# A change to a kernel

A Trainium2 kernel in raw Bass. Each change is traced through the code before it is run; then its result is given, and at the end why.

## The inputs

From the reference program:

~~~python
D_MODEL = 1024
BATCH = 1
SEQ = 256
DEPTH = 1
DEC_BATCH = 8
DEC_SEQ = 8
PAST_LEN = 2048
PAGE_SIZE = 128
MIX_WIDTH = D_MODEL
MOBA_HEADS = 8
MOBA_HEAD_DIM = 64
D_MOBA = MOBA_HEADS * MOBA_HEAD_DIM
MOBA_BLOCK = 256
MOBA_TOPK = 3
Q_BLOCK = 32
ROPE_THETA = 500000.0
ROPE_DIMS = MOBA_HEAD_DIM // 4
GLA_HEADS = 4
GLA_DK = 64
GLA_DV = 128
D_GLA_K = GLA_HEADS * GLA_DK
D_GLA = GLA_HEADS * GLA_DV
GLA_GATE_RANK = 16
GLA_GATE_NORM = 16.0
GLA_CHUNK = 64
D_FF = 2816
N_SUBLAYERS = 3
ALPHA = (2.0 * DEPTH) ** 0.25
BETA = (8.0 * DEPTH) ** -0.25
LN_EPS = 1e-5
RMS_EPS = 1e-6
MIX_COLS = (D_MOBA, D_MOBA, D_MOBA, D_GLA_K, D_GLA_K, D_GLA, D_GLA, GLA_GATE_RANK)
MIX_SPLITS = tuple(int(s) for s in np.cumsum(MIX_COLS)[:-1])
D_MIX_IN = int(sum(MIX_COLS))
kernel_name = 'hybrid_moba_gla_macaron_step'
_drawn_inputs = setup_inputs
def setup_inputs(seed: int = 0) -> dict:
    key = jax.random.key(seed)
    ks = jax.random.split(key, 21)
    n_pages = PAST_LEN // PAGE_SIZE
    n_phys = (DEC_BATCH * n_pages * 5) // 4
    def nrm(k, shape, scale):
        return jax.random.normal(k, shape, jnp.float32) * scale
    page_table = jax.random.permutation(ks[5], n_phys)[:DEC_BATCH * n_pages]
    page_table = page_table.reshape(DEC_BATCH, n_pages).astype(jnp.int32)
    return {
        'x_prompt': nrm(ks[0], (BATCH, SEQ, D_MODEL), 1.0),
        'x_sample': nrm(ks[1], (DEC_BATCH, DEC_SEQ, D_MODEL), 1.0),
        'cache_k': nrm(ks[2], (DEPTH, n_phys, PAGE_SIZE, MOBA_HEADS, MOBA_HEAD_DIM), 1.0),
        'cache_v': nrm(ks[3], (DEPTH, n_phys, PAGE_SIZE, MOBA_HEADS, MOBA_HEAD_DIM), 1.0),
        'state_gla': nrm(ks[4], (DEPTH, DEC_BATCH, GLA_HEADS, GLA_DK, GLA_DV), 1.0),
        'page_table': page_table,
        'c_prompt': nrm(ks[6], (BATCH, D_MODEL), 1.0),
        'c_sample': nrm(ks[7], (DEC_BATCH, D_MODEL), 1.0),
        'w_ada': nrm(ks[8], (DEPTH, D_MODEL, 3 * N_SUBLAYERS * D_MODEL), 0.5 * D_MODEL ** -0.5),
        'b_ada': nrm(ks[9], (DEPTH, 3 * N_SUBLAYERS * D_MODEL), 0.01),
        'ln_g': 1.0 + nrm(ks[10], (DEPTH, N_SUBLAYERS, D_MODEL), 0.01),
        'ln_b': nrm(ks[11], (DEPTH, N_SUBLAYERS, D_MODEL), 0.01),
        'w_ffn1_in': nrm(ks[12], (DEPTH, D_MODEL, 2 * D_FF), D_MODEL ** -0.5),
        'w_ffn1_out': nrm(ks[13], (DEPTH, D_FF, D_MODEL), BETA * D_FF ** -0.5),
        'w_mix_in': nrm(ks[14], (DEPTH, D_MODEL, D_MIX_IN), D_MODEL ** -0.5),
        'w_gk_up': nrm(ks[15], (DEPTH, GLA_GATE_RANK, D_GLA_K), GLA_GATE_RANK ** -0.5),
        'b_gk': nrm(ks[16], (DEPTH, D_GLA_K), 0.1),
        'gla_norm_g': 1.0 + nrm(ks[17], (DEPTH, GLA_DV), 0.01),
        'w_mix_out': nrm(ks[18], (DEPTH, MIX_WIDTH, D_MODEL), BETA * MIX_WIDTH ** -0.5),
        'w_ffn2_in': nrm(ks[19], (DEPTH, D_MODEL, 2 * D_FF), D_MODEL ** -0.5),
        'w_ffn2_out': nrm(ks[20], (DEPTH, D_FF, D_MODEL), BETA * D_FF ** -0.5),
    }
def setup_inputs(seed=0):
    import zlib
    import numpy as np
    out = dict(_drawn_inputs(seed))
    spreads = {}
    factors = {'ln_g': 3.106, 'gla_norm_g': 200.0, 'cache_v': 15.89, 'ln_b': 5.512, 'cache_k': 4.979}
    for name, (base, spread) in spreads.items():
        noise = np.random.default_rng([zlib.crc32(name.encode()), seed]).standard_normal(out[name].shape)
        drawn = base * np.exp(spread * noise) if base else spread * noise
        out[name] = __import__('jax').numpy.asarray(drawn.astype(out[name].dtype))
    for name, factor in factors.items():
        out[name] = (out[name] * factor).astype(out[name].dtype)
    return out
~~~

## The kernel

This version passes the check below. Parts that the changes do not touch are left out, as marked.

~~~python
from contextlib import ExitStack
import numpy as np
import concourse.bass as bass
from concourse import mybir
F32 = mybir.dt.float32
F32R = mybir.dt.float32r
I32 = mybir.dt.int32
ALU = mybir.AluOpType
ACT = mybir.ActivationFunctionType
X_AXIS = mybir.AxisListType.X
P = 128
D = 1024
KT = D // P
S = 256
NB, T = 8, 8
NS = NB * T
N = S + NS
# ... lines 18 to 20 left out
H, HD = 8, 64
HP = H // 2
# ... lines 23 to 44 left out
NCH = 24
SLOT = 2048
R = 4
A1, F1, O1, A2, MI, MO, F2, O2, END = 0, 8, 52, 68, 74, 86, 90, 112, 128
# ... lines 49 to 52 left out
READ = {"F1": 1, "O1": 23, "MI": 31, "MO": 43, "F2": 47, "O2": 69}
# ... lines 54 to 62 left out
def is_ada(n):
    return n < F1 or (F1 <= n < O1 and (n - F1) % 2 == 1) or A2 <= n < MI
# ... lines 65 to 101 left out
        fills += [("kd", 0), ("kd", 1)]
    if k == 15:
        fills += [("sp",)]
    return fills
def key_fills(i, j):
    return [("k", i, j, bi, p) for bi in range(2) for p in range(4)]
# ... lines 108 to 116 stand in the diff
GAPS[8] += [("nv", t) for t in range(3)]
GAPS[10] += [("nvg", t) for t in range(3)]
FILLS = [key for gap in GAPS for key in gap]
IN_MI = len(FILLS)
AT_POINT = {x: x - 4 for x in range(4, 11)} | {x: x + 1 for x in range(11, 19)}
def point_fills(x):
# ... lines 123 to 150 left out
FILL_AT = {key: n for n, key in enumerate(FILLS)}
# ... lines 152 to 155 left out
def place_groups():
    queue, last, buf, before = [(RING_AT[MI] + x) % R for x in range(R)] + [IN_C, IN_H, IN_P], {}, [], []
# ... lines 158 to 170 left out
BANK[FILL_AT[("pick", NPAIR - 1)]] = 7
# ... lines 172 to 187 left out
def dve_through(n):
    return n + 1 - act_through(n)
def v_index(i, bi, g):
    return 8 * i + 4 * bi + g
def shape_constants():
    p = np.arange(P)
    parts = {}
    parts["ident"] = np.eye(P)
# ... lines 196 to 209 stand in the diff
    ang = (pos[None, :] * inv.astype(np.float32)[:, None]).astype(np.float32)
# ... lines 211 to 217 stand in the diff
    parts["reset"] = reset
    q = p[:, None]
    c1 = np.where(np.arange(P)[None] <= q, 0.0, NEG)
    c2 = np.where(np.arange(S)[None] <= q + P, 0.0, NEG)
    parts["causal"] = np.concatenate([c1, c2], 1)
    c_, bi_, hh_, t_ = p // 32, p // 16 % 2, p // 8 % 2, p % 8
    own = np.full((P, NPAIR, NS), NEG)
# ... lines 225 to 228 left out
    parts["own"] = own.reshape(P, -1)
    f = np.arange(4 * HD)[None]
    parts["diag"] = ((f // P == bi_[:, None]) & (f // HD % 2 == hh_[:, None])).astype(float)
    f = np.arange(HP * 2 * T)[None]
    parts["sel"] = ((f // 16 == c_[:, None]) & (f // 8 % 2 == bi_[:, None]) & (f % 8 == t_[:, None])).astype(float)
    tie = (np.arange(NBLK)[None, :] < np.arange(NBLK)[:, None]).astype(float)
    parts["tie"] = np.broadcast_to(tie.reshape(1, -1), (P, NBLK * NBLK))
    j, i = p[:, None], p[None, :]
    masks = [(j // 8 == i // 8) & (j <= i)]
    for hf in (8, 16, 32, 64):
        masks.append((j // (2 * hf) == i // (2 * hf)) & (j // hf % 2 == 0) & (i // hf % 2 == 1))
    parts["gmask"] = np.stack(masks, 1).reshape(P, -1).astype(float)
    parts["bmask"] = (np.arange(NB)[None] == q // T).astype(float)
    at, out = {}, []
    w = 0
    for name, a in parts.items():
        at[name] = (w, w + a.shape[1])
        w += a.shape[1]
        out.append(a)
    return at, np.ascontiguousarray(np.concatenate(out, 1).astype(np.float32))
CAT, CTAB = shape_constants()
# ... lines 250 to 257 left out
def layer_kernel(nc, a, o):
    ctx = ExitStack()
    with ctx:
        def sb(name, shape, dt=F32, where=ctx):
            return where.enter_context(nc.sbuf_tensor(name, shape, dt))
        def sem(name):
            return ctx.enter_context(nc.semaphore(name))
        cst = sb("cst", [P, CTAB.shape[1]])
        def C(name, rows=P):
            lo, hi = CAT[name]
            return cst[0:rows, lo:hi]
# ... lines 269 to 273 left out
        kT = sb("kT", [P, 2, HP, 512])
# ... lines 275 to 295 left out
        zsum = sb("zsum", [P, N])
        rstd = sb("rstd", [P, N])
        eb_kept = sb("eb_kept", [P, 2 * NS])
        sg = sb("sg", [P, 2, N])
        hf = sb("hf", [P, 2, N])
# ... lines 301 to 306 left out
        Qz = sb("Qz", [P, NB, HP, 32])
        knew = sb("knew", [P, HP, NS])
        vnew = sb("vnew", [P, H * HD])
# ... lines 310 to 323 left out
        with ExitStack() as mixer:
            M = sb("M", [P, NCH, N], F32, mixer)
# ... lines 326 to 341 left out
        def raw_view(n):
            if n == MO:
                return M[:, :, :].rearrange("p c n -> p (c n)")[:, 0:SLOT]
            if A2 <= n < A2 + 2:
                return (in_hh, in_hl)[n - A2][:, :]
            return W[:, 0:SLOT] if n == MO + 1 else raw[:, RING_AT[n] % R, :]
        def landing(n):
# ... lines 349 to 355 stand in the diff
        def page_at(b, j):
            if b == IN_H:
                half = (pages_h, pages_l)[j // 2][:, HP:KT, :].rearrange("p c n -> p (c n)")
                return half[:, 512 * (j % 2):512 * (j % 2) + 512]
            if b == IN_M:
                return M[:, :, :].rearrange("p c n -> p (c n)")[:, 512 * j:512 * j + 512]
            if b == IN_W:
                return W[:, 512 * j:512 * j + 512]
            if b == IN_C:
                half = (used_up, M[:, CVG:CVG + 4, :].rearrange("p c n -> p (c n)"))[j // 2]
                return half[:, 512 * (j % 2):512 * (j % 2) + 512]
# ... lines 367 to 372 stand in the diff
            return B[BANK[FILL_AT[key]]][:, :]
        taken = [0]
        def cut(w):
            taken[0] += w
            assert taken[0] <= WORK
            return W[:, taken[0] - w:taken[0]]
# ... lines 379 to 389 left out
        att01 = M[:, CV:CV + 4, :].rearrange("p c n -> p (c n)")[:, 0:512].rearrange("p (h i) -> p h i", h=GH)
# ... lines 391 to 393 left out
        gtmp = M[:, CQG:CQG + 4, :].rearrange("p c n -> p (c n)")
        gsq = [sg[:, 0, :], hf[:, 0, :], sg[:, 1, :], hf[:, 1, :]]
        prob_own, PT_own, om = arow[:, 0, 0:P], arow[:, 0, P:2 * P], arow[:, 1, :]
        qgT, kgT, ggT = M[:, CQG:CQG + 2, :], M[:, CKG:CKG + 2, :], M[:, CGG:CGG + 4, :]
# ... lines 398 to 402 left out
        own_mask = C("own").rearrange("p (i s) -> p i s", i=NPAIR)
        tie_mask = C("tie").rearrange("p (n m) -> p n m", n=NBLK)
        gmask = C("gmask").rearrange("p (l i) -> p l i", l=5)
# ... lines 406 to 414 left out
        act_step, dve_step, pool_step = sem("act_step"), sem("dve_step"), sem("pool_step")
        c_sig, c_silu, c_T, c_ready, c_zero = sem("c_sig"), sem("c_silu"), sem("c_T"), sem("c_ready"), sem("c_zero")
        prm_T, x_T, x_copied = sem("prm_T"), sem("x_T"), sem("x_copied")
        out_read = sem("out_read")
        ada_row, ada_comb, ada_sum = sem("ada_row"), sem("ada_comb"), sem("ada_sum")
        hs_ready, h_ready, hh_ready, hl_ready = sem("hs_ready"), sem("h_ready"), sem("hh_ready"), sem("hl_ready")
        hs_scaled, hs_mult = sem("hs_scaled"), sem("hs_mult")
        sig_ready, g_ready = sem("sig_ready"), sem("g_ready")
        z_ready, zsum_ready = sem("z_ready"), sem("zsum_ready")
# ... lines 424 to 429 stand in the diff
        g_abs, g_ln, g_D, g_e, g_qk = sem("g_abs"), sem("g_ln"), sem("g_D"), sem("g_e"), sem("g_qk")
        g_eb, kd_diff, g_kd, kd_ready, att_ready = (sem("g_eb"), sem("kd_diff"), sem("g_kd"), sem("kd_ready"),
                                                    sem("att_ready"))
        go_sq, go_r, go_o, go_hi, go_done = sem("go_sq"), sem("go_r"), sem("go_o"), sem("go_hi"), sem("go_done")
        rows_zero, s_rows = sem("rows_zero"), sem("affine_rows_landed")
        z_turned, moments, y_root, y_rstd = sem("z_turned"), sem("moments"), sem("y_root"), sem("y_rstd")
# ... lines 436 to 438 left out
        tp_filled, tp_act, tp_dve = sem("tp_filled"), sem("tp_act"), sem("tp_dve")
# ... lines 440 to 469 left out
        def _(sp):
# ... lines 471 to 475 left out
            def wait_used(n):
                kind, i, g, bi = PAGE_GROUPS[n]
                if kind == "k":
                    sp.wait_ge(tp_filled, FILL_AT[("k", i, g, bi, 3)] + 1)
                else:
                    sp.wait_ge(v_used, v_index(i, bi, g) + 1)
            def wait_free(t):
# ... lines 483 to 485 left out
                elif n == MO:
                    wait_used(LAST_GROUP[IN_M])
                elif n == MO + 1:
                    wait_used(LAST_GROUP[IN_W])
                elif MO + 2 <= n < F2 + 2:
                    wait_used(LAST_GROUP[RING_AT[n] % R])
                elif n >= R:
# ... lines 493 to 531 left out
            def load_pages(n):
# ... lines 533 to 541 left out
                elif b == IN_H or b == IN_P:
                    sp.wait_ge(used, MI + 12)
                elif b == IN_C:
                    sp.wait_ge(roped, 8)
                    sp.wait_ge(tp_filled, FILL_AT[("nvg", 2)] + 1)
                elif b == IN_M:
                    sp.wait_ge(tp_filled, FILL_AT[("ps", 7)] + 1)
                elif b == IN_W:
                    sp.wait_ge(stored, 4 * 16)
                    sp.wait_ge(tp_filled, FILL_AT[("go", 3)] + 1)
                else:
                    sp.wait_ge(lo_ready, split_through(MI + 8 + (b - RING_AT[MI]) % R))
# ... lines 554 to 567 left out
            for i in range(11):
# ... lines 569 to 572 left out
                if i == 1:
                    sp.dma_start(cst[:, EARLY:], a["ctab"][:, EARLY:]).then_inc(s_cst, 16)
# ... lines 575 to 620 left out
        def _(pe):
# ... lines 622 to 667 left out
            def early_slot(k):
                t = At(MO + k)
                vh, vl = split_view(wh, t.n0, "wide"), split_view(wl, t.n0, "wide")
                parts = [(c, 0, N) for c in range(HP, KT)] + [(c, 0, S) for c in range(HP)]
# ... lines 672 to 726 left out
            def hidden_out(base, read, hidden_before, between):
                pe.wait_ge(g_ready, hidden_before + 11)
                for i in range(4):
                    for j in range(4):
                        if j % 2 == 0:
                            pe.wait_ge(out_read, i * 2 + (read + j // 2 - 1))
# ... lines 733 to 739 left out
            def norm_mean(s):
# ... lines 741 to 747 left out
                pe.matmul(MEAN, C("mean"), Z[:, KT - 1, :], start=False, stop=True).then_inc(mean_ready, 1)
# ... lines 749 to 795 left out
            pe.wait_ge(out_read, 1)
# ... lines 797 to 811 left out
            for i in range(11):
                for j in range(2):
                    pe.wait_ge(out_read, i * 2 + (READ["F1"] + j - 1))
# ... lines 815 to 832 left out
            pe.wait_ge(out_read, READ["MI"])
            def turn_bank(key):
                n, m = FILL_AT[key], BEFORE[FILL_AT[key]]
                if m is not None:
                    if on_act(FILLS[m]):
                        pe.wait_ge(tp_act, act_through(m))
                    else:
                        pe.wait_ge(tp_dve, dve_through(m))
                return tb(key)
            def wait_act(key):
                pe.wait_ge(tp_act, act_through(FILL_AT[key]))
            def wait_dve(key):
                pe.wait_ge(tp_dve, dve_through(FILL_AT[key]))
# ... lines 846 to 849 left out
            def turn_keys(i, j, bi):
                at = wait_pages(("k", i, j, bi))
                for p in range(4):
# ... lines 853 to 855 left out
                    m.then_inc(tp_filled, 1)
# ... lines 857 to 866 left out
            def own_scores(i):
# ... lines 868 to 872 left out
                m.then_inc(tp_filled, 1)
            def turn_probs(i):
                for q in range(5):
# ... lines 876 to 883 left out
                    m.then_inc(tp_filled, 1)
# ... lines 885 to 905 left out
            def pick_heads(i):
# ... lines 907 to 911 left out
                m.then_inc(tp_filled, 1)
            def prompt_scores(h):
# ... lines 914 to 917 left out
                pe.matmul(bank[:, P:3 * P], q[:, P:S], k_[:, 0:S], start=True, stop=True).then_inc(tp_filled, 1)
            def turn_prompt(h):
# ... lines 920 to 923 left out
                m.then_inc(tp_filled, 1)
            def prompt_values(c):
                bank = turn_bank(("po", c))
                wait_act(("pt", 2 * c + 1))
                for hh in range(2):
                    o_ = bank[HD * hh:HD * hh + HD, :]
                    vs, pT = slice((2 * c + hh) * HD, (2 * c + hh + 1) * HD), ppT[hh]
# ... lines 931 to 933 left out
                m.then_inc(tp_filled, 1)
            def level(lv):
                pe.wait_ge(g_qk, lv + 1)
                banks = [turn_bank(("ga", lv, odd)) for odd in range(2)]
                tiles = (0, 1) if lv < 5 else (0,)
                for t in tiles:
                    t0 = TILES[t][0]
                    i0 = t0 if lv < 5 else P
                    for h in range(GH):
# ... lines 943 to 946 left out
                        if t == tiles[-1] and h >= 2:
                            m.then_inc(tp_filled, 1)
                if lv == 0:
                    banks = [turn_bank(("ga2", odd)) for odd in range(2)]
                    for h in range(GH):
# ... lines 952 to 954 left out
                        if h >= 2:
                            m.then_inc(tp_filled, 1)
            def gla_out(c):
                heads = (2 * c, 2 * c + 1)
                outs = [turn_bank(("go", h)) for h in heads]
# ... lines 960 to 968 left out
                for b in range(NB):
                    bs = slice(S + T * b, S + T * (b + 1))
                    for out, h in zip(outs, heads):
                        rows = slice(GK * (h % 2), GK * (h % 2) + GK)
                        m = pe.matmul(out[:, bs], st[rows, b, c, :], tQ[rows, c, bs], start=False, stop=(b == NB - 1))
                        if b == NB - 1:
                            m.then_inc(tp_filled, 1)
            def group_mean(h):
                bank = turn_bank(("gm", h))
                pe.wait_ge(go_sq, h + 1)
                pe.matmul(bank[:, 0:N], C("gmean"), gsq[h], start=True, stop=True).then_inc(tp_filled, 1)
            def turn_kd():
                bank = turn_bank(("kd", 0))
# ... lines 982 to 986 left out
                m.then_inc(tp_filled, 1)
                bank = turn_bank(("kd", 1))
                for c in range(GP):
                    m = pe.transpose(bank[0:NS, c * P:(c + 1) * P], tK[:, c, S:N], ident)
                m.then_inc(tp_filled, 1)
            def state_prompt():
                bank = turn_bank(("sp",))
# ... lines 994 to 1001 left out
                m.then_inc(tp_filled, 1)
            def state_products(pair):
                bank = B[4 + pair]
                pe.wait_ge(km_ready, 2 * pair + 2)
                if pair < 3:
                    pe.wait_ge(out_read, READ["MO"] + (2 if pair == 0 else 3))
# ... lines 1008 to 1039 left out
            def first_of_mixer():
                t = At(MI)
# ... lines 1042 to 1044 left out
                rg = turn_bank(("rg",))
# ... lines 1046 to 1050 left out
                    m = pe.matmul(rg[0:RANK, 0:N], wrgl[:, k, :], Hh[:, k, :], start=False, stop=(k == KT - 1))
                m.then_inc(tp_filled, 1)
                low_pieces(t, "wide", 0)
            def gates_up():
                wait_act(("rg",))
                pe.wait_ge(mod_ready, 1)
# ... lines 1057 to 1066 stand in the diff
                    for x in range(4):
                        m = pe.transpose(bank[0:tn, x * P:(x + 1) * P], M[:, base + x, t0:t0 + tn], ident)
                    m.then_inc(tp_filled, 1)
            def gap(n):
                if n == 0:
# ... lines 1072 to 1080 stand in the diff
                if n >= 6:
                    level(n - 6)
                if n == 8:
                    pe.wait_ge(out_read, READ["MI"] + 8)
                    turn_back("nv", CV)
                if n == 10:
                    pe.wait_ge(out_read, READ["MI"] + 10)
# ... lines 1088 to 1090 left out
            for n in range(1, 12):
                pe.wait_ge(out_read, READ["MI"] + n - 1)
                pair_slot(At(MI + n), "wide", 2 * (n % 2))
                gap(n)
            pe.wait_ge(out_read, READ["MI"] + 12)
# ... lines 1096 to 1117 left out
            for i in range(NPAIR):
# ... lines 1119 to 1151 left out
                for j in range(4):
# ... lines 1153 to 1157 left out
                    if i == NPAIR - 1 and j == EARLY_SLOT[0]:
                        pe.wait_ge(go_done, 1)
                        wait_dve(("po", HP - 1))
# ... lines 1161 to 1177 left out
            pe.wait_ge(out_read, READ["MO"] + 1)
# ... lines 1179 to 1186 left out
            pe.wait_ge(out_read, READ["F2"])
# ... lines 1188 to 1194 left out
            for i in range(5):
                for j in range(4):
                    pe.wait_ge(out_read, i * 4 + (READ["F2"] + j + 1))
# ... lines 1198 to 1204 left out
            for i in range(4):
                for j in range(4):
                    if j % 2 == 0:
                        pe.wait_ge(out_read, i * 2 + (READ["O2"] + j // 2 - 1))
# ... lines 1209 to 1216 left out
        def _(act):
# ... lines 1218 to 1241 left out
            def norm_squares(s):
                act_(root_probe[:, :], C("eps"), ACT.Sqrt).then_inc(act_step, 1)
# ... lines 1244 to 1247 left out
            def norm_root(s):
                act.wait_ge(sq_used, 4 * s + 4)
                act_(rstd[:, :], VAR, ACT.Sqrt, bias=C("eps")).then_inc(std_ready, 1)
            act.dma_start(crow[0:1, :], a["c_prompt"]).then_inc(s_c, 16)
            act.dma_start(crow[1:NC, :], a["c_sample"]).then_inc(s_c, 16)
            act.dma_start(cst[:, 0:EARLY], a["ctab"][:, 0:EARLY]).then_inc(s_early, 16)
# ... lines 1254 to 1282 left out
            for i in range(11):
                for j in range(2):
                    act.wait_ge(used, F1 + 4 * i + 2 * j + 1)
                    act.wait_ge(out_read, i * 2 + (READ["F1"] + j - 1))
                    act_(sg[:, j, :], B[2 * j][:, 0:N], ACT.Sigmoid).then_inc(sig_ready, 1)
# ... lines 1288 to 1304 left out
            def wait_fill(key):
                act.wait_ge(tp_filled, FILL_AT[key] + 1)
            def keys_act(i, j, bi):
                for p in range(4):
                    key = ("k", i, j, bi, p)
                    if on_act(key):
# ... lines 1311 to 1313 left out
                        else:
                            act.wait_ge(used, MI + 12)
# ... lines 1316 to 1340 left out
            def out_high(i):
                wait_fill(("pick", i))
                act_(Hh[:, 0:HP, S + 2 * T * i:S + 2 * T * (i + 1)],
                     tb(("pick", i))[:, 0:HP * 2 * T].rearrange("p (c s) -> p c s", c=HP)).then_inc(o_hi, 1)
# ... lines 1345 to 1350 left out
            def prompt_high(c):
                wait_fill(("po", c))
                act_(Hh[:, c, 0:S], tb(("po", c))[:, 0:S]).then_inc(po_hi, 1)
            def prompt_turned(h):
# ... lines 1355 to 1357 left out
                act_(ppT[h % 2], tb(("pt", h))[:, 0:3 * P]).then_inc(tp_act, 1)
# ... lines 1359 to 1366 left out
            def mix(k):
# ... lines 1368 to 1380 left out
                if k in (13, 14):
                    for h in (2 * (k - 13), 2 * (k - 13) + 1):
                        wait_fill(("go", h))
                        act_(gsq[h], tb(("go", h))[:, 0:N], ACT.Square).then_inc(go_sq, 1)
                if k == 14:
                    act.wait_ge(stored, 4 * 16)
                    wait_fill(("kd", 0))
                    act_(kdn[:, 0:2, :], tb(("kd", 0)).rearrange("p (t f) -> p t f", t=2)).then_inc(tp_act, 1)
                    wait_fill(("kd", 1))
                    act_(kdn[0:NS, 2, :], tb(("kd", 1))[0:NS, 0:256]).then_inc(tp_act, 1)
# ... lines 1391 to 1394 left out
                if k == 15:
                    act.wait_ge(tp_dve, dve_through(FILL_AT[("gm", GH - 1)]))
                    step(act_(gv, gv, ACT.Ln))
                    act_(gv, gv, ACT.Exp, scale=-0.5).then_inc(go_r, 1)
                if k == 18:
                    act.wait_ge(go_o, 1)
                    act.wait_ge(v_used, v_index(2, 0, 3) + 1)
                    act_(Hh[:, HP:KT, :].rearrange("p c n -> p (c n)"), gtmp).then_inc(go_hi, 1)
            def turned_back(name, dst):
                for t, (_, tn) in enumerate(TILES):
                    wait_fill((name, t))
                    if name == "nv" and t == 2:
                        act_(vnew[0:NS, :], tb((name, t))[0:NS, :]).then_inc(new_ready, 1)
                    act_(dst[0:tn, t, :], tb((name, t))[0:tn, :]).then_inc(tp_act, 1)
            for n in range(12):
                act.wait_ge(used, MI + n + 1)
                c, b0 = 2 * MI_TILES[n], 2 * (n % 2)
                if n < 10:
                    act_(M[:, c, :], B[b0][:, 0:N]).then_inc(act_step, 1)
                    step.k += 1
                    act_(M[:, c + 1, :], B[b0 + 1][:, 0:N]).then_inc(out_read, 1)
                    high(At(MI + n + 2))
                else:
                    for h in range(2):
                        act_(M[:, c + h, :], B[b0 + h][:, 0:N], ACT.Sigmoid).then_inc(mi_sig, 1)
                if n == 0:
                    wait_fill(("rg",))
                    act_(hf[0:RANK, 0, :], tb(("rg",))[0:RANK, 0:N]).then_inc(tp_act, 1)
# ... lines 1423 to 1428 left out
                if n == 4:
                    act.wait_ge(roped, 4)
# ... lines 1431 to 1438 left out
                if n == 5:
                    act.wait_ge(roped, 8)
                    act_(knew[:, :, :], M[:, CK:CK + HP, S:N]).then_inc(new_ready, 1)
# ... lines 1442 to 1449 left out
            for odd in range(2):
                wait_fill(("ga", 5, odd))
                act_(att01.rearrange("p (h two) i -> p two h i", two=2)[:, odd],
                     tb(("ga", 5, odd))[:, 0:2 * P].rearrange("p (h i) -> p h i", h=GP)).then_inc(tp_act, 1)
# ... lines 1454 to 1516 left out
            act.wait_ge(tp_act, act_through(FILL_AT[("kd", 1)]))
# ... lines 1518 to 1529 left out
            for k in range(2):
                act.wait_ge(used, F2 + k + 1)
                act_(sg[:, k, :], B[2 * k][:, 0:N], ACT.Sigmoid).then_inc(sig_ready, 1)
                high(At(F2 + k + 2))
            for i in range(5):
                for j in range(4):
                    act.wait_ge(used, At(F2 + 2 + j, i, 4)(lambda m: m + 1))
                    act.wait_ge(out_read, i * 4 + (READ["F2"] + j + 1))
                    act_(sg[:, j % 2, :], B[2 * (j % 2)][:, 0:N], ACT.Sigmoid).then_inc(sig_ready, 1)
# ... lines 1539 to 1544 left out
            act_(token_shift[:, 0:1], C("eps"), ACT.Sqrt).then_inc(act_step, 1)
            act.wait_ge(moments, 1)
            act_(token_rstd[:, :], token_mv[:, :, 1], ACT.Sqrt, bias=C("eps")).then_inc(y_root, 1)
# ... lines 1548 to 1554 left out
        def _(dve):
# ... lines 1556 to 1566 left out
            def strip_sum(unit):
# ... lines 1568 to 1576 left out
                dve.tensor_reduce(mod[:, 4 * pair:4 * pair + 4, :], src, X_AXIS, ALU.add).then_inc(ada_sum, 1)
# ... lines 1578 to 1608 left out
            def sample_shift(s, lo, hi):
                ds = (scaled if s else Z)[:, lo:hi, S:N].rearrange("p k (b t) -> p k b t", b=NB)
                dve.wait_ge(hs_mult, 2 * s + 1 + (1 if lo else 0))
                dve.tensor_tensor(ds, ds, samples(3 * s)[:, lo:hi], ALU.add).then_inc(hs_ready, 1)
# ... lines 1613 to 1677 left out
            def residual(k, bank, g, last, done):
# ... lines 1679 to 1690 left out
                if last:
                    m.then_inc(out_read, 1)
                    dve.wait_ge(out_read, done)
# ... lines 1694 to 1697 left out
            def norm(s):
# ... lines 1699 to 1703 left out
                for j in (2, 3):
                    dve.wait_ge(sq_ready, 4 * s + j + 1)
                    dve.tensor_tensor(sq[:, j, 0, :], sq[:, j, 0, :], sq[:, j, 1, :], ALU.add).then_inc(sq_sum, 1)
# ... lines 1707 to 1709 left out
            def hidden(k, j, read):
                step(dve.tensor_tensor(hf[:, j, :], sg[:, j, :], B[2 * j][:, 0:N], ALU.mult))
                dve.tensor_tensor(hf[:, j, :], hf[:, j, :], B[2 * j + 1][:, 0:N], ALU.mult).then_inc(out_read, 1)
                dve.wait_ge(out_read, read)
# ... lines 1714 to 1718 left out
                dve.tensor_tensor(gl, hf[:, j, :], f32(gh), ALU.subtract).then_inc(g_ready, 1)
# ... lines 1720 to 1723 left out
            dve.tensor_copy(prmT[:, :], B[1][:, 0:NPRM]).then_inc(out_read, 1)
            dve.wait_ge(out_read, 1)
# ... lines 1726 to 1773 left out
            def wait_fill(key):
                dve.wait_ge(tp_filled, FILL_AT[key] + 1)
            def wait_act(key):
                dve.wait_ge(tp_act, act_through(FILL_AT[key]))
            def keys_dve(i, j, bi):
                for p in range(4):
                    key = ("k", i, j, bi, p)
                    if not on_act(key):
# ... lines 1782 to 1784 left out
                        dve.tensor_copy(kT[:, bi, :, p * P:(p + 1) * P], tb(key).rearrange("p (c s) -> p c s", c=HP)
                                        ).then_inc(tp_dve, 1)
            def block_values(i, j):
                dve.wait_ge(s_out, 2 * (4 * i + j) + 2)
                src = B[j % 2][:, :].rearrange("p (n k) -> p n k", n=2)
                dve.tensor_reduce(gate[:, 2 * j:2 * j + 2], src, X_AXIS, ALU.add).then_inc(dve_step, 1)
                step.k += 1
                dve.tensor_reduce(bmax[:, 2 * j:2 * j + 2], src, X_AXIS, ALU.max).then_inc(s_dve, 1)
            def own(i):
# ... lines 1794 to 1796 left out
                dve.tensor_tensor(dst, tb(("own", i))[:, 0:NS], own_mask[:, i, :], ALU.add).then_inc(tp_dve, 1)
                dve.wait_ge(tp_dve, dve_through(n))
                dve.tensor_reduce(bmax[:, NBLK:NBLK + 1], dst, X_AXIS, ALU.max).then_inc(own_ready, 1)
            def choose(i):
                dve.wait_ge(dve_step, step.base + step.k)
# ... lines 1802 to 1823 left out
            def probs_dve(i, q):
# ... lines 1825 to 1831 left out
                dve.tensor_copy(dst, src).then_inc(tp_dve, 1)
# ... lines 1833 to 1839 left out
            def out_low(i):
                dve.wait_ge(o_hi, i + 1)
                ts = slice(S + 2 * T * i, S + 2 * T * (i + 1))
                dve.tensor_tensor(Hl[:, 0:HP, ts], tb(("pick", i))[:, 0:HP * 2 * T].rearrange("p (c s) -> p c s", c=HP),
                                  f32(Hh[:, 0:HP, ts]), ALU.subtract).then_inc(tp_dve, 1)
            def prompt_max(h):
# ... lines 1846 to 1850 left out
                dve.tensor_tensor(pr, tb(("ps", h))[:, 0:3 * P], C("causal"), ALU.add).then_inc(tp_dve, 1)
                dve.wait_ge(tp_dve, dve_through(n))
                dve.tensor_reduce(m_[:, 0:1], pr[:, 0:P], X_AXIS, ALU.max).then_inc(dve_step, 1)
                step.k += 1
                step(dve.tensor_reduce(m_[:, 1:2], pr[:, P:3 * P], X_AXIS, ALU.max))
                dve.tensor_scalar(m_[:, 2:4], m_[:, 0:2], -HD ** -0.5, None, ALU.mult).then_inc(ps_max, 1)
            def prompt_norm(h):
# ... lines 1858 to 1860 left out
                dve.tensor_scalar(pr[:, 0:P], pr[:, 0:P], m_[:, 6:7], None, ALU.mult).then_inc(dve_step, 1)
                step.k += 1
                dve.tensor_scalar(pr[:, P:3 * P], pr[:, P:3 * P], m_[:, 7:8], None, ALU.mult).then_inc(ps_norm, 1)
            def prompt_low(c):
                dve.wait_ge(po_hi, c + 1)
                dve.tensor_tensor(Hl[:, c, 0:S], tb(("po", c))[:, 0:S], f32(Hh[:, c, 0:S]), ALU.subtract
                                  ).then_inc(tp_dve, 1)
# ... lines 1868 to 1884 left out
            def level_qk(lv):
                ns = N if lv == 0 else S
                dve.wait_ge(g_e, lv + 1)
                dve.scalar_tensor_tensor(out=tQ[:, :, 0:ns], in0=qgT[:, :, 0:ns], scalar=PS, in1=tE[:, :, 0:ns],
                                         op0=ALU.mult, op1=ALU.mult).then_inc(dve_step, 1)
# ... lines 1890 to 1892 left out
                dve.wait_ge(dve_step, step.base + step.k)
            def level_masks(lv):
                mk = gmask[:, lv, :].unsqueeze(1).unsqueeze(1).broadcast_to([P, 2, GP, P])
                dst = att[:, 0:2, :, :]
                for odd in range(2):
                    n = FILL_AT[("ga", lv, odd)]
                    wait_fill(("ga", lv, odd))
                    src = tb(("ga", lv, odd)).rearrange("p (t h i) -> p t h i", t=2, h=GP)
                    to = (masked if lv else dst).rearrange("p t (h two) i -> p two t h i", two=2)[:, odd]
                    dve.tensor_tensor(to, src, mk, ALU.mult).then_inc(tp_dve, 1)
                    dve.wait_ge(tp_dve, dve_through(n))
                if lv == 0:
                    mk = gmask[0:NS, 0, 0:NS].unsqueeze(1).broadcast_to([NS, GP, NS])
                    for odd in range(2):
                        wait_fill(("ga2", odd))
                        src = tb(("ga2", odd))[0:NS, 0:2 * P].rearrange("p (h i) -> p h i", h=GP)[:, :, 0:NS]
                        to = att[0:NS, 2, :, 0:NS].rearrange("p (h two) i -> p two h i", two=2)[:, odd]
                        dve.tensor_tensor(to, src, mk, ALU.mult).then_inc(tp_dve, 1)
                    dve.wait_ge(tp_dve, dve_through(FILL_AT[("ga2", 1)]))
                    dve.sem_inc(att_ready, 1)
                else:
                    dve.tensor_tensor(dst, dst, masked, ALU.add).then_inc(att_ready, 1)
                    dve.wait_ge(att_ready, lv + 1)
            def gla_scaled(h):
# ... lines 1917 to 1919 left out
                dve.scalar_tensor_tensor(out=gtmp[:, N * h:N * (h + 1)], in0=tb(("go", h))[:, 0:N],
                                         scalar=prmT[:, ng:ng + 1], in1=ggT[:, h, :], op0=ALU.mult, op1=ALU.mult
                                         ).then_inc(tp_dve, 1)
            def gla_var(h):
                wait_fill(("gm", h))
                dve.tensor_scalar(gv[:, N * h:N * (h + 1)], tb(("gm", h))[:, 0:N], RMS_EPS, None, ALU.add
                                  ).then_inc(tp_dve, 1)
            def state_new(b):
                dve.wait_ge(st_out, b // 2 + 1)
                for c in range(GP):
                    at = 256 * (b % 2) + c * GV
                    m = dve.scalar_tensor_tensor(out=st[:, b, c, :], in0=st[:, b, c, :],
                                                 scalar=eb[:, c, T * b + T - 1:T * b + T],
                                                 in1=B[4 + b // 2][:, at:at + GV], op0=ALU.mult, op1=ALU.add)
                m.then_inc(st_new, 1)
            def mix(k):
# ... lines 1936 to 1967 left out
                if k == 19:
                    dve.wait_ge(go_hi, 1)
                    dve.tensor_tensor(Hl[:, HP:KT, :].rearrange("p c n -> p (c n)"), gtmp,
                                      f32(Hh[:, HP:KT, :]).rearrange("p c n -> p (c n)"), ALU.subtract
                                      ).then_inc(go_done, 1)
            b_gk = PRM_AT["b_gk"]
            def gates_in():
                for c in range(GP):
                    wait_fill(("z", c))
                    dve.tensor_scalar(tD[:, c, :], tb(("z", c))[:, 0:N], prmT[:, b_gk + c:b_gk + c + 1], None, ALU.add
                                      ).then_inc(tp_dve, 1)
                dve.wait_ge(tp_dve, dve_through(FILL_AT[("z", 1)]))
# ... lines 1980 to 1990 stand in the diff
                step(dve.tensor_scalar(tD[:, :, :], tD[:, :, :], 0.0, None, ALU.min))
                step(dve.tensor_tensor(tD[:, :, :], tD[:, :, :], tQ[:, :, :], ALU.subtract))
                for c in range(GP):
                    step(dve.tensor_tensor_scan(bb[:, c, :], C("reset"), tD[:, c, :], 0.0, ALU.mult, ALU.add))
            for n in range(12):
                if n == 1:
# ... lines 1997 to 2002 left out
                if n < 10:
                    low(At(MI + n + 2))
                else:
                    for h in range(2):
                        dve.wait_ge(mi_sig, 2 * (n - 10) + h + 1)
                        c = 2 * MI_TILES[n] + h
                        m = dve.tensor_tensor(M[:, c, :], M[:, c, :], B[2 * (n % 2) + h][:, 0:N], ALU.mult)
                        if h:
                            m.then_inc(out_read, 1)
                            dve.wait_ge(out_read, READ["MI"] + n + 1)
# ... lines 2013 to 2020 left out
                if n == 5:
                    dve.wait_ge(out_read, READ["MI"] + 6)
# ... lines 2023 to 2104 left out
            for k in range(4):
                if k < 2:
                    dve.wait_ge(mo_whole, k + 1)
                elif k == 2:
# ... lines 2109 to 2114 left out
                residual(2 * k + 1, B[MO_BANKS[k] + 1], 5, True, READ["MO"] + k + 1)
# ... lines 2116 to 2122 left out
            for k in range(2):
                dve.wait_ge(sig_ready, FC + k + 1)
                hidden(k, k, READ["F2"] + k + 1)
                low(At(F2 + k + 2))
            for i in range(5):
                for j in range(4):
# ... lines 2129 to 2131 left out
                    hidden(i * 4 + (2 + j), j % 2, i * 4 + (READ["F2"] + 3 + j))
# ... lines 2133 to 2137 left out
            for i in range(3):
                for j in range(4):
                    if j % 2:
                        dve.wait_ge(used, At(O2 + j, i, 4)(lambda m: m + 1))
                        residual(i * 2 + j // 2, B[j // 2], 8, True, i * 2 + (READ["O2"] + j // 2 + 1))
# ... lines 2143 to 2145 left out
            residual(6, B[0], 8, True, READ["O2"] + 7)
            low(At(O2 + 15))
            def token_stats(part):
                dve.wait_ge(z_turned, (4, 7, 8)[part])
                for t, (t0, tn) in enumerate(TILES):
                    dve.bn_stats(stat[0:tn, t, part, :], Y_BANKS[3 * (part > 0) + t][0:tn, STAT_COLS[part]]
                                 ).then_inc(dve_step, 1)
# ... lines 2153 to 2157 left out
            residual(7, B[1], 8, True, READ["O2"] + 8)
            token_stats(2)
            dve.wait_ge(dve_step, step.base + step.k)
            for t, (t0, tn) in enumerate(TILES):
                m = dve.bn_aggr(token_mv[0:tn, t, :], stat[0:tn, t, :, :].rearrange("p s x -> p (s x)"))
                if t < 2:
                    m.then_inc(dve_step, 1)
# ... lines 2165 to 2167 left out
            dve.wait_ge(dve_step, step.base + step.k)
# ... lines 2169 to 2173 left out
            for n, (half, t) in enumerate(Y_GROUPS):
                if n not in Y_ON_POOL:
# ... lines 2176 to 2179 left out
                    dve.scalar_tensor_tensor(out=xn[0:tn, t, fs], in0=xn[0:tn, t, fs],
                                             scalar=token_rstd[0:tn, t:t + 1], in1=b_rows[0:tn, fs],
                                             op0=ALU.mult, op1=ALU.add).then_inc(y_dve, 1)
        @block.gpsimd
        def _(pool):
# ... lines 2185 to 2191 left out
            def sum_tiles(s):
# ... lines 2193 to 2196 left out
                step(pool.tensor_copy(zsum[:, :], Z[:, 0, :]))
                for k in range(1, KT - 2):
                    pool.wait_ge(z_ready, KT * s + k + 1)
                    m = pool.tensor_tensor(zsum[:, :], zsum[:, :], Z[:, k, :], ALU.add)
                    if k < KT - 3:
                        step(m)
# ... lines 2203 to 2214 stand in the diff
            pool.wait_ge(tp_act, act_through(FILL_AT[("nv", 2)]))
            pool.dma_start(o["v_prompt"].rearrange("(t p) f -> p t f", p=P), vn[:, 0:2, :]).then_inc(stored, 16)
            pool.dma_start(o["v_sample"], vn[0:NS, 2, :]).then_inc(stored, 16)
            pool.wait_ge(tp_act, act_through(FILL_AT[("sp",)]))
            pool.dma_start(o["gla_prompt"].rearrange("(c h) k v -> (h k) c v", h=2), stp).then_inc(stored, 16)
            sum_tiles(1)
# ... lines 2221 to 2224 left out
            for m, n in enumerate(Y_ON_POOL):
# ... lines 2226 to 2230 left out
                pool.tensor_tensor(xn[0:tn, t, fs], xn[0:tn, t, fs], b_rows[0:tn, fs], ALU.add).then_inc(y_pool, 1)
_OUTS = {
    "y_prompt": ((S, D), (1, S, D)), "y_sample": ((NS, D), (NB, T, D)),
    "k_prompt": ((S, H * HD), (1, 1, S, H, HD)), "v_prompt": ((S, H * HD), (1, 1, S, H, HD)),
    "gla_prompt": ((GH, GK, GV), (1, 1, GH, GK, GV)),
    "k_sample": ((NS, H * HD), (1, NB, T, H, HD)), "v_sample": ((NS, H * HD), (1, NB, T, H, HD)),
    "gla_sample": ((NB * GH, GK, GV), (1, NB, GH, GK, GV)),
}
_SHAPES = {
    "x_prompt": (S, D), "x_sample": (NS, D), "cache_k": (NPHYS, PAGE, H * HD), "cache_v": (NPHYS, PAGE, H * HD),
# ... lines 2241 to 2245 left out
def kernel(**inputs):
# ... lines 2247 to 2250 left out
    for name, shape in _SHAPES.items():
        v = np.ascontiguousarray(inputs[name]).reshape(shape)
# ... lines 2253 to 2261 left out
~~~

## The check

Each version is built for the chip and then run in the instruction-level simulator with its race detector on. The run must end, and the outputs must be finite and agree with the reference within bounds. A version can fail by a data race, a semaphore race, a deadlock, NaN or inf, wrong values, a read of memory that it has not written, or a refusal by the build. The simulator fills memory that was never written with NaN and refuses most reads of bytes that still belong to an earlier tile.

## Change 1, to the kernel above

~~~diff
--- before.py
+++ after.py
@@ -108,9 +108,7 @@
 PAGE_GROUPS = [("k", 0, j, bi) for j in range(4) for bi in range(2)]
 GAPS = [[] for _ in range(12)]
 GAPS[0] = [("rg",)]
-GAPS[1] = [("z", 0), ("z", 1), ("rot", 0), ("rot", 1)]
-for _p in range(1, 4):
-    GAPS[1 + _p] = [("rot", 2 * _p), ("rot", 2 * _p + 1)]
+GAPS[1] = [("z", 0), ("z", 1)]
 GAPS[5] = [("nk", t) for t in range(3)]
 for _lv in range(6):
     GAPS[6 + _lv] += mix_fills(7 + _lv)
@@ -196,14 +194,6 @@
     parts["mean"] = np.full((P, P), 1.0 / D)
     parts["gmean"] = np.full((P, P), 1.0 / GV)
     parts["eps"] = np.full((P, 1), LN_EPS)
-    rot = np.zeros((P, P))
-    for m in range(P):
-        d = m % HD
-        if d < 8:
-            rot[m + 8, m] = -1.0
-        elif d < 16:
-            rot[m - 8, m] = 1.0
-    parts["rot"] = rot
     half = 8
     inv = np.float32(500000.0) ** (-np.arange(half, dtype=np.float32) / np.float32(half))
     pos = np.concatenate([np.arange(S), np.tile(PAST + np.arange(T), NB)]).astype(np.float32)
@@ -211,7 +201,8 @@
     cos, sin = np.ones((P, N)), np.zeros((P, N))
     for m in range(P):
         if m % HD < 16:
-            cos[m], sin[m] = np.cos(ang[m % 8]), np.sin(ang[m % 8])
+            cos[m], sin[m] = np.cos(ang[m % 8]), np.sin(ang[m % 8]) * (-1.0 if m % HD < 8 else 1.0)
+    parts["spare"] = np.zeros((P, 64))
     parts["cos"], parts["sin"] = cos, sin
     reset = np.ones((P, N))
     reset[:, [0] + [S + T * b for b in range(NB)]] = 0.0
@@ -349,7 +340,7 @@
             if A2 <= n < A2 + 2:
                 return landed_a2[n - A2]
             return landed_mo[n - MO] if MO <= n < MO + 2 else landed[RING_AT[n] % R]
-        used_up = cst[:, CAT["rot"][0]:CAT["reset"][1]]
+        used_up = cst[:, CAT["spare"][0]:CAT["reset"][1]]
         def masked_keys(b):
             room = Qz[:, :, :, :].rearrange("p b c s -> p (b c s)") if b < 4 else used_up
             return room[0:NS, 256 * (b % 4):256 * (b % 4) + 256]
@@ -367,6 +358,8 @@
             if b == IN_P:
                 return PT[:, 4 * j:4 * j + 4, :].rearrange("p k s -> p (k s)")
             return ring[:, 4 * b + j, :]
+        def neighbour(c):
+            return (sg[:, 0, :], sg[:, 1, :], hf[:, 1, :], zsum[:, :])[c % 4]
         def late_out(k):
             return (B[OB], tb(("pick", NPAIR - 1)))[k][0:NS, 0:256]
         def tb(key):
@@ -424,6 +417,7 @@
         mean_ready, d_ready, sq_ready, sq_used = sem("mean_ready"), sem("d_ready"), sem("sq_ready"), sem("sq_used")
         std_ready = sem("std_ready")
         rg_hi, rg_lo, mi_sig = sem("rg_hi"), sem("rg_lo"), sem("mi_sig")
+        swapped, swap_zero = [sem(f"swapped_{i}") for i in range(4)], sem("swap_zero")
         roped, mod_ready = sem("roped"), sem("mod_ready")
         new_ready = sem("new_ready")
         ps_max, ps_exp, ps_norm, po_hi = sem("ps_max"), sem("ps_exp"), sem("ps_norm"), sem("po_hi")
@@ -1057,10 +1051,6 @@
                 for c in range(GP):
                     pe.matmul(turn_bank(("z", c))[:, 0:N], wgk[:, c * P:(c + 1) * P], hf[0:RANK, 0, :], start=True,
                               stop=True).then_inc(tp_filled, 1)
-            def rotate(c):
-                pe.wait_ge(out_read, READ["MI"] + c // 2 + 1)
-                pe.matmul(turn_bank(("rot", c))[:, 0:N], C("rot"), M[:, c, :], start=True, stop=True
-                          ).then_inc(tp_filled, 1)
             def turn_back(name, base):
                 for t, (t0, tn) in enumerate(TILES):
                     bank = turn_bank((name, t))
@@ -1072,9 +1062,6 @@
                     ada_turn(8)
                 if n == 1:
                     gates_up()
-                if 1 <= n <= 4:
-                    rotate(2 * n - 2)
-                    rotate(2 * n - 1)
                 if n == 5:
                     pe.wait_ge(roped, 8)
                     turn_back("nk", CK)
@@ -1980,11 +1967,11 @@
                 dve.scalar_tensor_tensor(out=tE[:, :, :], in0=tD[:, :, :], scalar=-1.0, in1=tD[:, :, :], op0=ALU.mult,
                                          op1=ALU.max).then_inc(g_abs, 1)
             def rope(c):
-                wait_fill(("rot", c))
-                dve.tensor_tensor(hf[:, 1, :], tb(("rot", c))[:, 0:N], C("sin"), ALU.mult).then_inc(tp_dve, 1)
+                dve.wait_ge(swapped[c % 4], 64 * (c // 4 + 1))
+                dve.tensor_tensor(neighbour(c), neighbour(c), C("sin"), ALU.mult).then_inc(dve_step, 1)
+                step.k += 1
                 step(dve.tensor_tensor(M[:, c, :], M[:, c, :], C("cos"), ALU.mult))
-                dve.wait_ge(tp_dve, dve_through(FILL_AT[("rot", c)]))
-                dve.tensor_tensor(M[:, c, :], M[:, c, :], hf[:, 1, :], ALU.add).then_inc(roped, 1)
+                dve.tensor_tensor(M[:, c, :], M[:, c, :], neighbour(c), ALU.add).then_inc(roped, 1)
                 dve.wait_ge(roped, c + 1)
             def gates_out():
                 dve.wait_ge(g_ln, 1)
@@ -2203,12 +2190,23 @@
                 m.then_inc(zsum_ready, 1)
             sum_tiles(0)
             pool.wait_ge(sq_used, 4)
+            pool.memset(sg[:, :, :], 0.0).then_inc(swap_zero, 1)
+            pool.memset(hf[:, 1, :], 0.0).then_inc(swap_zero, 1)
+            pool.memset(zsum[:, :], 0.0).then_inc(swap_zero, 1)
             step(pool.memset(vgn[NS:P, 2, :], 0.0))
             pool.memset(att[NS:P, 2, :, :], 0.0).then_inc(rows_zero, 1)
             pool.wait_ge(rows_zero, 1)
             pool.wait_ge(ada_comb, len(UNITS))
             pool.memset(prob_own[:, NS:P], 0.0).then_inc(pad_zero, 1)
             pool.wait_ge(pad_zero, 2)
+            pool.wait_ge(swap_zero, 3)
+            for c in range(2 * HP):
+                pool.wait_ge(out_read, READ["MI"] + c // 2 + 1)
+                if c >= 4:
+                    pool.wait_ge(roped, c - 3)
+                for row in (0, 8, HD, HD + 8):
+                    pool.dma_start(neighbour(c)[row:row + 8, :], M[row ^ 8:(row ^ 8) + 8, c, :]
+                                   ).then_inc(swapped[c % 4], 16)
             pool.wait_ge(tp_act, act_through(FILL_AT[("nk", 2)]))
             pool.dma_start(o["k_prompt"].rearrange("(t p) f -> p t f", p=P), kn[:, 0:2, :]).then_inc(stored, 16)
             pool.dma_start(o["k_sample"], kn[0:NS, 2, :]).then_inc(stored, 16)
~~~

### Trace

1. The diff, hunk by hunk.
- `GAPS`: the eight `("rot", c)` fills leave; `FILL_AT`, `BEFORE` and the `tp_filled` and `tp_dve` counts shift.
- `shape_constants`: `rot` (128 columns) goes; `sin` is negated where `m % HD < 8`; `spare` (64 zero columns) enters before `cos`.
- `used_up` starts at `CAT["spare"][0]`.
- `neighbour(c)` names `sg[:,0]`, `sg[:,1]`, `hf[:,1]`, `zsum`.
- Semaphores `swapped[0..3]`, `swap_zero` are added.
- PE loses `rotate` and its calls.
- DVE `rope` waits on `swapped`, multiplies `neighbour(c)` in place.
- Pool zeroes the neighbours, then issues 32 SBUF-to-SBUF DMAs out of `M`.

2. Values. `rot[m + 8, m] = -1.0` gave row m = -M[m+8] for d < 8, and row m = +M[m-8] for d in 8..15. The DMAs use `row ^ 8`: 0←8, 8←0, 64←72, 72←64. The sign sits in `sin`. Rows 16..63 and 80..127 have `sin` 0 and were zeroed, so they stay 0 through the in-place multiply. The result matches the old formula.

3. Width of `used_up`. It is now 64 + 320 + 320 + 320 = 1024 columns, formerly 1088. `page_at` needs `512 * 1 + 512` = 1024; `masked_keys(7)` ends at 256·3 + 256 = 1024. Both fit exactly. `EARLY` is defined in lines left out.

4. Semaphores. Four DMAs of 16 give 64 per c; `rope(c)` waits `64 * (c // 4 + 1)`: 64 for c = 0..3, 128 for c = 4..7. Can c = 4's increments meet the wait for 64? `pool.wait_ge(roped, c - 3)` holds c = 4 until roped ≥ 1, after `rope(0)` passed its wait; c = 7 needs roped ≥ 4. Each wait is the full count. `swapped` and `swap_zero` raise the semaphore total by five. The pool memsets also increment `swap_zero` three times, met by `wait_ge(swap_zero, 3)`.

5. Steps inside `rope`. `dve.wait_ge(roped, c + 1)` closes the add. The DMA read of `M[:, c]` finishes before `swapped` fills, so the in-place write to `M` follows it. The DMA read follows ACT's write by `out_read ≥ READ["MI"] + c // 2 + 1`, the same value `rotate` used: 32 for c = 0, 35 for c = 7.

6. Memsets against earlier readers. They follow `pool.wait_ge(sq_used, 4)`. Norm 0's variance needs all `Z`, hence all of `hidden_out` (`g_ready`), hence every DVE read of `sg` and `hf` in `hidden`; the mean matmul over `zsum` precedes it on PE. The exact `sq` aliasing and the increments of `sq_used` are left out. Whether `sq` views `sg`/`hf` cannot be seen; if so, `sq_used ≥ 4` is the count ACT itself uses for the final variance in `norm_root`, so it covers those reads.

7. Later writers of the neighbours. `gsq` writes `sg`, `hf` at ACT `mix(13)` and `mix(14)`, after `act.wait_ge(roped, 8)` at n == 5. `sum_tiles(1)` writes `zsum` after pool's wait on `("nk", 2)`, which PE fills after `roped ≥ 8`. `hf[0:RANK, 0, :]` is the other half. `eb_kept` hints at aliasing of other GLA buffers; those views (lines 379–401) are partly left out. These close.

8. Deadlock through pool. Pool reaches the DMAs only after `pool.wait_ge(ada_comb, len(UNITS))` and `pad_zero ≥ 2`. PE does `ada_turn(8)` in gap 0; `is_ada` slots end at `MI`, so the units finish near gap 0, before `rope`. The first `pad_zero` increment is left out. If it sat on DVE after `rope`, a cycle would form; nothing printed shows that. `out_read` for n < 10 comes from ACT, which needs `used`, which needs DVE `low(At(MI + n))`. ACT at n == 4 waits `roped ≥ 4` after its `out_read` increment (36), enough for c = 7's need of 35. DVE `rope(c)` formerly waited for a fill that itself required the same `out_read` value, so no new forward dependence arises from that wait.

9. Waits removed with `rotate` on PE. `pe.wait_ge(out_read, ...)` is repeated at the loop head `READ["MI"] + n - 1`. The `turn_bank` waits on `tp_dve` went too. Formerly PE learned nothing of `M` writes that it now lacks: `turn_back("nk")` waits `roped ≥ 8`, which covers q and k columns. `BEFORE` is rebuilt from `FILLS`, so `("nk", t)` waits on whichever earlier fill owns its bank. `BANK` assignment lines are left out; if banks cycle by index, the shift by eight is handled by `turn_bank`.

10. Wait removed from DVE: `wait_fill(("rot", c))`. It told DVE that PE had passed the constants. `C("sin")`, `C("cos")` may lie beyond `EARLY`, loaded by `sp.dma_start(cst[:, EARLY:], ...)` on `s_cst`. DVE `gates_in` waits `("z", c)` before; whether PE waits `s_cst` before that fill or DVE waits it directly is left out. The PE wait was not inside the removed `rotate`, so it remains somewhere at or before gap 1 if `rot` was late.

11. Overwrite of `used_up` by pages. `IN_C` loads wait `roped ≥ 8` and `("nvg", 2)`, covering the `cos`/`sin` reads. `spare` is never read as a constant.

12. Pool neighbours. The memsets touch different buffers; the DMAs wait `swap_zero ≥ 3`, which the Trainium skill, "GPSIMD Engine Reference", makes necessary since consecutive Pool instructions are no barrier. DMA partition slices start at 8 and 72 through dim 0, legal for a DMA. Four DMAs write disjoint rows. For c ≥ 4 the write follows DVE's read by `roped`. Does ACT use `sg` between? Its mixer sigmoids write `M`, not `sg`. The GLA scratch `tD`, `tE`, `tQ` come from slices of `Z`.

13. Weighing. No printed line yields a certain fault. Open points: DVE ordering to `s_cst`, the first `pad_zero` increment, and the banks, all in lines left out. The riskiest new access is the DMA refill of `neighbour(c)` for c ≥ 4 over DVE's in-place use, closed by `pool.wait_ge(roped, c - 3)`. The forecast is a pass, with a data race the likeliest alternative.

Verdict before the run: it passes the check (chance of passing: 62 in 100).

### Result

The version failed with a data race.

~~~text
RaceCondition: Serialization hazard (Pool instruction with Q7 core 4 writing SBUF partitions 64-79 then Pool instruction with Q7 core 0 writing SBUF partitions 64-79): the earlier instruction is Pool instruction #17 and engine Pool is only synchronized with Pool instructions through #14 when the current instruction issues; two Q7 cores both reading, or both writing, the same 16 SBUF partitions at the same time can corrupt data and hang the Pool engine (seen on trn2 hardware). Make the Pool engine wait for the earlier instruction's completion before it issues the current one.
Earlier instruction:
I-11982 :  PL Memset out=[dt.float32@zsum_set:[[320, 128], [1, 320]]] mode=Const constant=0  update:S[swap_zero]++1
Current instruction:
I-11983 :  PL Memset out=[dt.float32@W_set+585728:[[9088, 64], [1, 512]]] mode=Const constant=0  update:S[pool_step]++1
~~~

## Trying a fix

The message names two Pool memsets. Instruction #17, I-11982, is `pool.memset(zsum[:, :], 0.0)`. It starts at partition 0, so core 4 writes partitions 64-79. I-11983 is `step(pool.memset(vgn[NS:P, 2, :], 0.0))`. It starts at partition `NS` = 64 and covers 64 partitions, so core 0 writes 64-79. Pool is synchronized only through #14, because the change put three memsets before the `vgn` one and placed `pool.wait_ge(swap_zero, 3)` only before the DMAs. Both cores may write the same 16 partitions at once, although the tensors differ. The repair has to complete all three full-height memsets before the partition origin moves to 64. Moving the existing wait does so. The later `att` and `prob_own` memsets already follow waits, through `step` and `rows_zero`.

~~~diff
--- before.py
+++ after.py
@@ -2194,4 +2194,5 @@
             pool.memset(hf[:, 1, :], 0.0).then_inc(swap_zero, 1)
             pool.memset(zsum[:, :], 0.0).then_inc(swap_zero, 1)
+            pool.wait_ge(swap_zero, 3)
             step(pool.memset(vgn[NS:P, 2, :], 0.0))
             pool.memset(att[NS:P, 2, :, :], 0.0).then_inc(rows_zero, 1)
@@ -2200,5 +2201,4 @@
             pool.memset(prob_own[:, NS:P], 0.0).then_inc(pad_zero, 1)
             pool.wait_ge(pad_zero, 2)
-            pool.wait_ge(swap_zero, 3)
             for c in range(2 * HP):
                 pool.wait_ge(out_read, READ["MI"] + c // 2 + 1)
~~~

All three increments of `swap_zero` come from memsets ahead of the moved wait, so the count 3 is reachable and no cycle forms. The `vgn` memset then follows completion of #17 and both memsets before it, and the DMAs remain behind the same wait. No space is added. A pass is likelier than not; the main risk is a second fault hidden behind the first, in the order of the constants' load before `C("sin")` or in the banks after the removed fills. Chance of passing: 70 in 100.

The patched version passed the check.

The pass confirms that waiting for `swap_zero` to reach 3 before the `vgn` memset cures the reported hazard, with no second fault in the check; the patched version was not run on a chip. The whole exchange by DMA is kept. Given up is only overlap of the three new memsets with `vgn`'s. That `att`'s memset follows a wait through `step` is a guess, since the body of `step` is left out.

## Why change 1 failed

The rule comes from the message: two Q7 cores may not both write, or both read, the same 16 partitions unordered, whatever the bytes. Cores are counted from the operand's start partition. Before the change nothing full-height stood between `pool.wait_ge(sq_used, 4)` and the `vgn` memset, and the message's "through #14", the instruction before the three new memsets, shows that the earlier Pool work was already covered.

On the chip, the message reports that such a pair can corrupt data and hang the Pool engine, seen on trn2.

The trace in hindsight. Step 12 went wrong: "The memsets touch different buffers". It took disjoint bytes as sufficient, cited the page saying consecutive Pool instructions are no barrier, and applied it only to the DMAs. The cue was printed: three new memsets over all 128 partitions, then `vgn[NS:P, 2, :]`, while `pool.wait_ge(swap_zero, 3)` came after three further memsets (`vgn`, `att`, `prob_own`). Comparing start partitions of neighbouring Pool instructions would have raised it.

Step 13 was therefore wrong that "No printed line yields a certain fault", and it named the wrong riskiest access. The counts hold on recount: 1024 against 1088 columns, 64 and 128 on `swapped`, `out_read` 32 and 35, 36 at n == 4. Step 12 was loose in calling the DMA wait on `swap_zero` necessary and in crediting the page for it: a DMA needs an ordinary completion wait on the memsets, and `pool.wait_ge(rows_zero, 1)`, on the later `att` memset, already stood ahead of the DMAs. The trace named no second fault, and the patched version showed none.

To carry over. When Pool compute instructions are added next to existing ones, compare start partitions and partition ranges, not only buffers: where both write, or both read, and the ranges overlap from different starts (128 rows from 0, then 64 rows from 64), check that a wait, direct or by way of another engine, puts the earlier one's completion before the later one issues.
